# A change to a kernel

A Trainium2 kernel in raw Bass. Each change is traced through the code before it is run; then its result is given, and at the end why.

## The inputs

From the reference program:

~~~python
D_MODEL = 1024
BATCH = 1
SEQ = 512
DEPTH = 2
CTX_LEN = 256
GRID_W = 64
POOL_WINDOWS = (2, 4, 8, 16)
POOL_GROUPS = len(POOL_WINDOWS)
POOL_GROUP_DIM = D_MODEL // 8
POOL_DIM = POOL_GROUPS * POOL_GROUP_DIM
MLA_HEADS = 8
QK_NOPE = 64
QK_ROPE = 32
V_DIM = 64
Q_LORA = D_MODEL // 4
KV_LORA = D_MODEL // 8
QK_DIM = QK_NOPE + QK_ROPE
KV_OFF = POOL_DIM + Q_LORA
MIX_IN = POOL_DIM + Q_LORA + KV_LORA + QK_ROPE
MIX_OUT = POOL_DIM + MLA_HEADS * V_DIM
ROPE_THETA = 10000.0
Q_BLOCK = 128
CONV_WIDTH = 31
N_EXPERTS = 16
EXPERT_FF = D_MODEL
CAPACITY_FACTOR = 2
EPS = 1e-6
N_EVEN = (DEPTH + 1) // 2
N_ODD = DEPTH // 2
kernel_name = "hybrid_pool_mla_conformer_ecmoe_dit"
_drawn_inputs = setup_inputs
def setup_inputs(seed: int = 0) -> dict:
    key = jax.random.key(seed)
    ks = jax.random.split(key, 32)
    nrm = lambda k, shape, s: jax.random.normal(k, shape, jnp.float32) * s
    D, L = D_MODEL, DEPTH
    return {
        "x": nrm(ks[0], (BATCH, SEQ, D), 1.0),
        "c": nrm(ks[1], (BATCH, D), 1.0),
        "ctx": nrm(ks[2], (BATCH, CTX_LEN, D), 1.0),
        "c_ctx": nrm(ks[3], (D,), 1.0),
        "ada_w": nrm(ks[4], (L, D, 6 * D), 0.5 * D ** -0.5),
        "ada_b": nrm(ks[5], (L, 6 * D), 0.02),
        "norm1_g": 1.0 + nrm(ks[6], (L, D), 0.02),
        "norm2_g": 1.0 + nrm(ks[7], (L, D), 0.02),
        "mix_w_in": nrm(ks[8], (N_EVEN, D, MIX_IN), D ** -0.5),
        "pool_w": nrm(ks[9], (N_EVEN, POOL_GROUPS, POOL_GROUP_DIM, POOL_GROUP_DIM), POOL_GROUP_DIM ** -0.5),
        "pool_scale": 1.0 + nrm(ks[10], (N_EVEN, POOL_DIM), 0.1),
        "q_norm_g": 1.0 + nrm(ks[11], (N_EVEN, Q_LORA), 0.02),
        "kv_norm_g": 1.0 + nrm(ks[12], (N_EVEN, KV_LORA), 0.02),
        "w_uq": nrm(ks[13], (N_EVEN, Q_LORA, MLA_HEADS * QK_DIM), Q_LORA ** -0.5),
        "w_ukv": nrm(ks[14], (N_EVEN, KV_LORA, MLA_HEADS * (QK_NOPE + V_DIM)), KV_LORA ** -0.5),
        "mix_w_out": nrm(ks[15], (N_EVEN, MIX_OUT, D), MIX_OUT ** -0.5),
        "conv_w_pw1": nrm(ks[16], (N_ODD, D, 2 * D), D ** -0.5),
        "conv_b_pw1": nrm(ks[17], (N_ODD, 2 * D), 0.02),
        "conv_w_dw": nrm(ks[18], (N_ODD, CONV_WIDTH, D), CONV_WIDTH ** -0.5),
        "conv_b_dw": nrm(ks[19], (N_ODD, D), 0.02),
        "conv_ln_g": 1.0 + nrm(ks[20], (N_ODD, D), 0.02),
        "conv_ln_b": nrm(ks[21], (N_ODD, D), 0.02),
        "conv_w_pw2": nrm(ks[22], (N_ODD, D, D), D ** -0.5),
        "conv_b_pw2": nrm(ks[23], (N_ODD, D), 0.02),
        "router_w": nrm(ks[24], (L, D, N_EXPERTS), D ** -0.5),
        "exp_wg": nrm(ks[25], (L, N_EXPERTS, D, EXPERT_FF), D ** -0.5),
        "exp_wu": nrm(ks[26], (L, N_EXPERTS, D, EXPERT_FF), D ** -0.5),
        "exp_wd": nrm(ks[27], (L, N_EXPERTS, EXPERT_FF, D), EXPERT_FF ** -0.5),
        "final_g": 1.0 + nrm(ks[28], (D,), 0.02),
    }
def setup_inputs(seed=0):
    import zlib
    import numpy as np
    out = dict(_drawn_inputs(seed))
    spreads = {}
    factors = {'ctx': 6.266,
     'c_ctx': 2.984,
     'norm1_g': 8.0,
     'norm2_g': 6.322,
     'q_norm_g': 8.0,
     'kv_norm_g': 8.0,
     'conv_b_pw1': 28.027,
     'conv_b_dw': 26.583,
     'conv_ln_g': 37.239,
     'conv_ln_b': 53.746,
     'conv_b_pw2': 28.82,
     'final_g': 7.479}
    for name, (base, spread) in spreads.items():
        noise = np.random.default_rng([zlib.crc32(name.encode()), seed]).standard_normal(out[name].shape)
        drawn = base * np.exp(spread * noise) if base else spread * noise
        out[name] = __import__('jax').numpy.asarray(drawn.astype(out[name].dtype))
    for name, factor in factors.items():
        out[name] = (out[name] * factor).astype(out[name].dtype)
    return out
~~~

## The kernel

This version passes the check below. Parts that the changes do not touch are left out, as marked.

~~~python
import concourse.bass as bass
import numpy as np
from concourse import mybir
from contextlib import ExitStack
D = 1024
N = 512
NCTX = 256
T = N // 128
CT = NCTX // 128
KT = T + CT
K8 = D // 128
HEADS = 8
# ... lines 13 to 27 left out
EXPERTS = 16
PAIRS = EXPERTS // 2
CAP = 2 * N // EXPERTS
# ... lines 31 to 36 left out
WINDOWS = ((0, 98), (98, 98), (196, 98), (294, 75), (369, 98), (467, 45))
# ... lines 38 to 40 left out
def window_tiles(w):
    first, size = WINDOWS[w]
    lo, hi = max(first - HALO, 0), min(first + size + HALO, N)
# ... lines 44 to 58 left out
def conv_tables():
# ... lines 60 to 62 left out
    def rows(at):
        turn = angle * ((at[:, None] * wave) % 128)
        return np.cos(turn), np.sin(turn)
    tab = np.zeros((128, TAB_WORDS))
    for i, (w, t) in enumerate(WINDOW_PARTS):
        first, size = WINDOWS[w]
        at = t * 128 + np.arange(128) - (first - HALO)
# ... lines 70 to 80 left out
def conditioning(s):
    return [("ada", (2 * s,), "S"), ("ada", (2 * s + 1,), "S"), ("sel", (s, 0), "V"), ("sel", (s, 1), "V")]
def l0_items():
# ... lines 84 to 86 left out
    o += [("zlat", (4,), "V"), ("zlat", (5,), "V"), ("params", (), "V"), ("zpool", (3,), "S"), ("zlat", (0,), "V"),
          ("latT", (4,), "S"), ("zpool", (2,), "S"), ("latT", (5,), "S"), ("zlat", (1,), "V"), ("latT", (0,), "S"),
          ("zpool", (1,), "S"), ("zlat", (2,), "V"), ("latT", (1,), "S"), ("zpool", (0,), "S"), ("zlat", (3,), "V"),
          ("latT", (2,), "S"), ("poolw", (3,), "S"), ("poolw", (2,), "S"), ("poolw", (1,), "S"), ("latT", (3,), "S"),
          ("poolw", (0,), "S")]
    o += [("value", (k,), "VS"[k % 2]) for k in range(KT)]
    for s in range(2, EARLY):
        o += conditioning(s)[2:]
    return o
# ... lines 96 to 115 stand in the diff
    return product_and_route("mix")
def conv_items():
    def pair(kind, i):
        return [(kind, (i, 0), "V"), (kind, (i, 1), "V")]
    def turn(t):
        return [("h1T", (t, 0), "V"), ("h1T", (t, 1), "S")]
    def swish(w):
        return [("lnT", (w, 0), "S"), ("lnT", (w, 1), "S")]
    def glu(t, n):
        return ("pwg", (t, n), "V"), ("pwa", (t, n), "V")
    spec = [("spec", (i, h), "S") for i in range(2) for h in range(2)]
    o = turn(0) + spec
    g, a = glu(0, 0)
    o += [g] + turn(1) + [a] + turn(2)
    g, a = glu(0, 1)
    o += [g, a] + turn(3)
# ... lines 132 to 140 left out
    o += [("pw2", (0, 0), "V")] + swish(3) + pair("inv", 4) + pair("fwd", 5)
    o += [("pw2", (0, 1), "V")] + pair("inv", 5) + swish(4) + [("pw2", (1, 0), "V")] + swish(5)
# ... lines 143 to 147 left out
def place(layer, kind, *args):
    return PLACES[(layer == 1, kind, args)]
# ... lines 150 to 152 left out
def drains(engine, through):
    return sum(e == engine for _, _, e in ITEMS[:through + 1])
# ... lines 155 to 172 left out
def last_use(g):
    name, i = ORDER[g]
    if name == "ada":
        return place(int(i >= 2 * SECTIONS - 2), "ada", i)
    if name == "pw1":
        return place(1, ("pwg", "pwa")[i % 2], T - 1, i // 2)
    return {"mixin": place(0, "zlat", T - 1), "mixout": place(0, "mix", T - 1, i),
            "pw2": place(1, "pw2", T - 1, i)}[name]
class Chain:
    def __init__(self, eng, sem):
        self.eng, self.sem, self.n = eng, sem, 0
    def __call__(self, ins):
        self.n += 1
        ins.then_inc(self.sem, 1)
        self.eng.wait_ge(self.sem, self.n)
def build(nc, x_in, c_in, ctx_in, cctx_in, ada_w, ada_b, norm1_g, norm2_g, mix_w_in, pool_w, pool_scale,
# ... lines 189 to 195 left out
    with stack:
        def sb(name, shape):
            return stack.enter_context(nc.sbuf_tensor(name, shape, fp32))
        def sem(name):
            return stack.enter_context(nc.semaphore(name))
        ring = sb("ring", [128, SLOTS, SLOT_WORDS])
        x = sb("x", [128, T, D])
        xn = sb("xn", [128, T, D])
        hT = sb("hT", [128, K8, N])
        ident = sb("ident", [128, 128])[:, :]
        ones = sb("ones", [128, 128])
        minus_half = sb("minus_half", [128, 1])
        cond_raw = sb("cond_raw", [128, 2, K8])
        cond = sb("cond", [128, K8, 32])
        ada_bias = sb("ada_bias", [128, 2, 6, K8])
        ng = sb("ng", [128, 2, 2, K8])
        cols = sb("cols", [128, 2, 6, 2, K8])
        amp = sb("amp", [128, 2, 2, 2, K8])
        router = sb("router", [128, 2, K8, EXPERTS])
        shift_parts = sb("shift_parts", [128, K8, EXPERTS])
        shift_sums = sb("shift_sums", [128, EXPERTS])
        shift_row = sb("shift_row", [128, EXPERTS])
        ranked_mark = sb("ranked_mark", [128, 1])
        g1_row = sb("g1_row", [128, D])
        g2_row = sb("g2_row", [128, D])
        vecT = sb("vecT", [128, VEC_ROWS])
        lng, lnb = (vecT[:, i * K8:(i + 1) * K8] for i in range(2))
        pscale, qg, kvg = vecT[:, 16:20], vecT[:, 20:22], vecT[:, 22:23]
        ssq = sb("ssq", [128, 22])
        ms = sb("ms", [128, 22])
        rstd = sb("rstd", [128, 22])
        lat_ssq = sb("lat_ssq", [128, KT, 2])
        lat_ms = sb("lat_ms", [128, KT, 2])
        lat_rstd = sb("lat_rstd", [128, KT, 2])
        ada_rows = sb("ada_rows", [128, 2, N])
        ARENA = 11450
        arena = sb("arena", [128, ARENA])
        def carver(at):
            here = [at]
            def cut(*shape):
# ... lines 236 to 238 left out
                v = arena[:, here[0]:here[0] + words]
                here[0] += words
                assert here[0] <= ARENA, here[0]
# ... lines 242 to 251 left out
        hcT = arena[:, 0:K8 * NCTX].rearrange("p (k n) -> p k n", k=K8)
# ... lines 253 to 259 left out
        maxima, biases, sums, recips = (head_cols[:, i, :] for i in range(4))
# ... lines 261 to 275 left out
        catT = hT
        hT_flat = hT[:, :, :].rearrange("p a b -> p (a b)")
# ... lines 278 to 282 left out
        assert T * N + 2 * LROW <= T * KT * 128
# ... lines 284 to 294 left out
        spare = [cut(SLOT_WORDS), hT[:, :, :].rearrange("p a b -> p (a b)")]
        spare_parts = [xn_flat[:, 2 * D:4 * D], g1_row[:, :], ada_rows[:, :, :].rearrange("p a b -> p (a b)")]
        ROUTE = ARENA - 224
        assert spare[0].offset + SLOT_WORDS <= arena[:, ROUTE:].offset
        cut = carver(ROUTE)
        aff = cut(T, EXPERTS)
        shifted = cut(T, EXPERTS)
# ... lines 302 to 305 left out
        affT = cut(N // 2)
# ... lines 307 to 313 left out
        LISTS = 32 + EXPERTS
        assert token_row.offset + CAP <= token_iota.offset
# ... lines 316 to 319 left out
        pw1_rows = cut(2, D)
        dwb_row = cut(D)
        tab = cut(TAB_WORDS)
        ln_stats = cut(2, 6)
        ln_mv = cut(2)
        ln_ms = cut(1)
        ln_rstd = cut(1)
        assert ln_rstd.offset + 1 <= arena[:, ROUTE:].offset
# ... lines 328 to 333 stand in the diff
        gates_dram = [[nc.dram_tensor(f"gates{l}{s}", (D,), fp32, kind="Internal").ap() for s in (2, 5)]
                      for l in range(2)]
        xn_dram = [nc.dram_tensor(f"xn_rows{i}", (N, D), fp32, kind="Internal").ap() for i in range(2)]
        PS = stack.enter_context(nc.psum_tensor("PS", [128, 8, N], fp32))
        first_bias_in = sem("first_bias_in")
        edges_in, pads_set, pooled = map(sem, ("edges_in", "pads_set", "pooled"))
        pool_rows_in, early_sum = sem("pool_rows_in"), sem("early_sum")
        cond_in, consts_in, params_in, small_in, attn_w_in = map(
            sem, ("cond_in", "consts_in", "params_in", "small_in", "attn_w_in"))
        x_arrived = [sem(f"x_arrived{t}") for t in range(T)]
        ctx_arrived = [sem(f"ctx_arrived{t}") for t in range(CT)]
        modulated_v, modulated_s = sem("modulated_v"), sem("modulated_s")
        slot_in = [sem(f"slot_in{q}") for q in range(SLOTS)]
        spare_in = [sem(f"spare_in{i}") for i in range(3)]
        moe_used = sem("moe_used")
        ones_set, cond_ready, filled, drained_v, drained_s = map(
            sem, ("ones_set", "cond_ready", "filled", "drained_v", "drained_s"))
        drained = {"V": drained_v, "S": drained_s}
        v_chain, p_chain = sem("v_chain"), sem("p_chain")
        ssq_ready, rstd_ready, xn_ready, x_updated = map(sem, ("ssq_ready", "rstd_ready", "xn_ready", "x_updated"))
        cols_ready, gates_saved, g1_in, g2_in = map(sem, ("cols_ready", "gates_saved", "g1_in", "g2_in"))
        late_filled, late_rows, late_turned, late_summed, late_added, section_summed = map(
            sem, ("late_filled", "late_rows", "late_turned", "late_summed", "late_added", "section_summed"))
        lat_ssq_ready, lat_rstd_ready = sem("lat_ssq_ready"), sem("lat_rstd_ready")
        q_staged, k_staged, v_staged, q_projected, k_projected, q_nope_done, k_nope_done, q_rope_done = map(
            sem, ("q_staged", "k_staged", "v_staged", "q_projected", "k_projected", "q_nope_done", "k_nope_done",
                  "q_rope_done"))
        max_step, scores_ready, bias_ready, exp_done, recip_done, exp_scaled, pT_ready, pT_drained, o_ready, o_done = map(
            sem, ("max_step", "scores_ready", "bias_ready", "exp_done", "recip_done", "exp_scaled", "pT_ready",
                  "pT_drained", "o_ready", "o_done"))
        odd_keys_set = sem("odd_keys_set")
        aff_exp_done, aff_ready, slots_ready = map(sem, ("aff_exp_done", "aff_ready", "slots_ready"))
        shift_ready, ranked = sem("shift_ready"), sem("ranked")
        xn_saved, iota_set, hot_built, xs_filled, xs_drained_v, xs_drained_s = map(
            sem, ("xn_saved", "iota_set", "hot_built", "xs_filled", "xs_drained_v", "xs_drained_s"))
        rows_in = [sem(f"rows_in{i}") for i in range(2)]
        silu_done, act_done, aT_filled, aT_drained_v, aT_drained_s, y_done, scat_filled, scat_added = map(
            sem, ("silu_done", "act_done", "aT_filled", "aT_drained_v", "aT_drained_s", "y_done", "scat_filled",
                  "scat_added"))
        tables_in, sig_done, ln_stats_done, ln_rstd_done, ln_ready, bias_in, bias_added = map(
            sem, ("tables_in", "sig_done", "ln_stats_done", "ln_rstd_done", "ln_ready", "bias_in", "bias_added"))
        final_in, out_ready, out_done = sem("final_in"), sem("out_ready"), sem("out_done")
# ... lines 376 to 382 left out
        def _(sp):
            sp.dma_start(cond_raw[:, 0, :], column(c_in[0, :])).then_inc(cond_in, 16)
            sp.dma_start(cond_raw[:, 1, :], column(cctx_in)).then_inc(cond_in, 16)
            sp.dma_start(ident, small_tab[:, 0:128]).then_inc(consts_in, 16)
            def slot_free(g):
# ... lines 388 to 396 left out
                else:
                    sp.wait_ge(filled, last_use(before) + 1)
            def load(g, parts):
                assert len(parts) == 1
# ... lines 401 to 427 left out
            assert at == VEC_ROWS
# ... lines 429 to 443 left out
            for l in range(2):
                sp.dma_start(router[:, l, :, :], router_w[l, :, :].rearrange("(p k) e -> p k e", k=K8))                  .then_inc(small_in, 16)
# ... lines 446 to 459 left out
                    sp.dma_start(dst, rows).then_inc(arrived, 16)
                    return
                sp.dma_start(spare_parts[0], rows[:, 0:2 * D]).then_inc(arrived, 16)
                for i in range(2):
                    sp.dma_start(spare_parts[1 + i], rows[:, (2 + i) * D:(3 + i) * D]).then_inc(arrived, 16)
            def spare_free(l, i):
                if i == 0 and l == 0:
                    sp.wait_ge(o_done, HEADS)
# ... lines 468 to 474 stand in the diff
                    sp.wait_ge(drained_v, drains("V", place(l, "sel", SECTIONS - 2 + l, 1)))
                    sp.wait_ge(rows_in[0], 16 * (PAIRS // 2 * l + 1))
            def load_spare(l, n, i):
                load_granule(l, n // 12, n % 12, (*spare, None)[i], spare_in[i])
            def load_slot(l, n):
                g = GRANULE[(f"moe{l}", n)]
                slot_free(g)
                load_granule(l, n // 12, n % 12, slot(g), slot_in[g % SLOTS])
# ... lines 483 to 549 left out
        def _(pe):
# ... lines 551 to 554 left out
            def drained_through(n, engines="VS"):
                for e in engines:
                    if drains(e, n):
                        pe.wait_ge(drained[e], drains(e, n))
# ... lines 559 to 586 left out
            def fill(n):
# ... lines 588 to 590 left out
                if before is not None:
                    e = ITEMS[before][2]
                    pe.wait_ge(drained[e], drains(e, before))
# ... lines 594 to 597 left out
                elif kind == "ada":
# ... lines 599 to 601 left out
                    if b in (0, 2):
                        beside, other = bank_of(n + 1)
                        if other is not None:
                            pe.wait_ge(drained[ITEMS[other][2]], drains(ITEMS[other][2], other))
# ... lines 606 to 619 left out
                elif kind == "sel":
                    drained_through(n - 1, "S")
# ... lines 622 to 637 left out
                elif kind in ("zlat", "zpool"):
                    t = args[0]
                    first = 4 if t < T else 0
                    a, b = (POOL, MIX_IN) if t < T else (POOL + QL, MIX_IN)
                    for i, k in enumerate(range(K8) if t < T else (0, 2, 1, 3, 4, 6, 5, 7)):
# ... lines 643 to 646 left out
                        if t == LAT_ORDER[0] or (kind, t) == ("zpool", T - 1):
                            pe.wait_ge(modulated_v if by_v else modulated_s, first + order + 1)
                        if kind == "zpool":
                            w = slot(G_MIXIN + k // 4)[:, (k % 4) * MIX_IN + t * 128:(k % 4) * MIX_IN + (t + 1) * 128]
                            last = nc.tensor.matmul(B, w, hT[:, k, :], start=i == 0, stop=i == K8 - 1)
                            continue
                        w = slot(G_MIXIN + k // 4)[:, (k % 4) * MIX_IN + a:(k % 4) * MIX_IN + b]
                        h = hT[:, k, t * 128:(t + 1) * 128] if t < T else hcT[:, k, (t - T) * 128:(t - T + 1) * 128]
                        last = nc.tensor.matmul(B[:, 0:b - a], h, w, start=i == 0, stop=i == K8 - 1)
                elif kind == "latT":
                    t = args[0]
                    pe.wait_ge(drained_v, drains("V", place(0, "zlat", t)))
                    if t == LAT_ORDER[0]:
                        pe.wait_ge(drained_v, drains("V", place(0, "params")))
# ... lines 661 to 671 left out
                elif kind == "value":
                    kt = args[0]
                    drained_through(place(0, "latT", 3), "S")
# ... lines 675 to 682 left out
                elif kind in ("hT", "h1T"):
                    t, half = args
                    if kind == "hT":
                        pe.wait_ge(x_updated, 8 * l + 2 * t + 2)
                    else:
                        pe.wait_ge(xn_ready, NORM[("n1", 1)] + t + 1)
                    rows = x if kind == "hT" else xn
                    for i in range(4):
                        last = transpose(B[:, i * 128:(i + 1) * 128], rows[:, t, 4 * half + i::K8])
# ... lines 692 to 703 stand in the diff
                        last = transpose(B[0:EXPERTS, i * 128:(i + 1) * 128], aff[:, 2 * args[0] + i, :])
                elif kind == "slotT":
                    pe.wait_ge(ranked, 1 + l)
                    keep_warm(2)
                    pe.wait_ge(slots_ready, 1 + l)
                    for i, row in enumerate((token_row, gates)):
                        for e in range(2):
                            last = nc.tensor.matmul(B[64 * e:64 * e + 64, i * PAIRS:(i + 1) * PAIRS], row[0:EXPERTS, :],
                                                    ident[0:EXPERTS, e:EXPERTS:2], start=True, stop=True)
# ... lines 713 to 717 left out
                elif kind in ("pwg", "pwa"):
                    t, c = args
                    drained_through(place(1, "h1T", t, 1))
# ... lines 721 to 723 left out
                    for k in range(K8):
                        last = nc.tensor.matmul(B, hT[:, k, t * 128:(t + 1) * 128], w[:, k, :],
                                                start=k == 0, stop=k == K8 - 1)
                elif kind == "fwd":
                    w, h = args
                    tiles = window_tiles(w)
                    pe.wait_ge(drained_v, drains("V", place(1, "pwa", tiles[-1], h)))
# ... lines 731 to 734 left out
                elif kind == "inv":
                    w, h = args
                    size = WINDOWS[w][1]
                    pe.wait_ge(drained_v, drains("V", place(1, "fwd", w, h)))
# ... lines 739 to 748 left out
                elif kind == "pw2":
                    t, half = args
                    wait_granule(G_PW2 + half)
                    ends = [w for w, (first, size) in enumerate(WINDOWS) if first < (t + 1) * 128]
                    pe.wait_ge(drained_s, drains("S", place(1, "lnT", ends[-1], 1)))
                    for k in range(K8):
                        w = slot(G_PW2 + half)[:, k * N:(k + 1) * N]
                        last = nc.tensor.matmul(B, hT[:, k, t * 128:(t + 1) * 128], w, start=k == 0, stop=k == K8 - 1)
                last.then_inc(filled, 1)
# ... lines 758 to 761 left out
            S = [PS[:, 2 * b:2 * b + 2, :].rearrange("p a b -> p (a b)") for b in range(2)]
# ... lines 763 to 773 left out
            def project_keys(j):
# ... lines 775 to 777 left out
                nc.tensor.matmul(S[0][:, 0:512], wk_stage, kvT[:, 0:512], start=True, stop=True)
# ... lines 779 to 790 left out
            def turn(h, qt):
                pe.wait_ge(exp_scaled, 4 * h + qt + 1)
                if not (isinstance(h, int) and h == 0 and qt == 0):
                    pe.wait_ge(pT_drained, 4 * h + qt)
                for k in range(KT):
                    last = transpose(PT[:, k * 128:(k + 1) * 128], exps[:, qt % 2, k * 128:(k + 1) * 128])
                last.then_inc(pT_ready, 1)
# ... lines 798 to 933 left out
            def pair(l, j, odd):
                g = j + PAIRS * l
                first, last_pair = (isinstance(j, int) and j == i for i in (0, PAIRS - 1))
# ... lines 937 to 973 left out
        def _(act_e):
            sc = nc.scalar
            def square(m, source, junk):
                sc.activation(junk, source, ACT.Square, accum_out=ssq[:, m:m + 1]).then_inc(ssq_ready, 1)
# ... lines 978 to 986 left out
            def drain(n):
# ... lines 988 to 990 left out
                if engine == "S":
                    act_e.wait_ge(filled, n + 1)
                    if drains("S", n - 1):
                        act_e.wait_ge(drained_s, drains("S", n - 1))
                if kind == "zlat":
                    t = args[0]
                    act_e.wait_ge(filled, n + 1)
# ... lines 998 to 1000 left out
                    if t < T:
                        sc.activation(lat_junk[:, 0:QL], B[:, 0:QL], ACT.Square, accum_out=lat_ssq[:, t, 0:1])
                        off = QL
                    sc.activation(lat_junk2, B[:, off:off + KVL], ACT.Square, accum_out=lat_ssq[:, t, 1:2])\
# ... lines 1005 to 1012 left out
                if kind == "logit":
                    t = args[0]
                    act_e.wait_ge(drained_v, drains("V", n))
                    sc.activation(shifted[:, t, :], shifted[:, t, :], ACT.Exp, accum_out=aff_cols[:, 1, t:t + 1])\
# ... lines 1017 to 1019 left out
                if kind == "pwg":
                    t, c = args
                    act_e.wait_ge(drained_v, drains("V", n))
                    sig = ada_rows[:, c, :]
                    sc.activation(sig, sig, ACT.Sigmoid).then_inc(sig_done, 1)
                    return
                if kind == "sel" and args in ((2, 1), (SECTIONS - 1, 1)):
                    act_e.wait_ge(drained_v, drains("V", n))
                    save_gate(*((0, 2) if args[0] == 2 else (1, 5)))
                    return
                if kind == "sel" and args == (1, 1):
                    act_e.wait_ge(drained_v, drains("V", n))
                    act_e.wait_ge(drained_s, drains("S", n))
                    for k in (2, 3, 6, 7):
                        sc.activation(hcT[:, k, :], hcT[:, k, :], ACT.Identity, bias=cols[:, 0, 0, 1, k:k + 1],
                                      scale=amp[:, 0, 0, 1, k:k + 1]).then_inc(modulated_s, 1)
                    for k in range(1, K8, 2):
                        sc.activation(hT[:, k, :], hT[:, k, :], ACT.Identity, bias=cols[:, 0, 0, 0, k:k + 1],
                                      scale=amp[:, 0, 0, 0, k:k + 1]).then_inc(modulated_s, 1)
                    return
                if engine != "S":
                    return
                if kind == "ada":
                    last = sc.activation(ada_rows[:, args[0] % 2, :], B, ACT.Copy)
                elif kind == "xT":
                    last = sc.activation(hT[:, args[0], :], B, ACT.Copy)
                elif kind == "cT":
                    k = 2 * args[0]
                    last = sc.activation(hcT[:, k:k + 2, :], B.rearrange("p (k n) -> p k n", k=2), ACT.Copy)
                elif kind == "zpool":
# ... lines 1050 to 1052 left out
                    last = sc.activation(u_padded[:, g % 2, 8:8 + N], B, ACT.Copy)
                elif kind == "latT":
                    t = args[0]
                    act_e.wait_ge(attn_w_in, 16 * 4)
                    if t < T:
                        for i in range(2):
                            sc.activation(qlatT[:, i, t * 128:(t + 1) * 128], B[:, i * 128:(i + 1) * 128], ACT.Copy,
                                          scale=qg[:, i:i + 1])
                    at = (t - T if t >= T else CT + t) * 128
                    sc.activation(kvT[:, at:at + 128], B[:, 256:384], ACT.Copy, scale=kvg[:, 0:1])
                    last = sc.activation(kT[64:128, at:at + 128], B[0:64, 384:512], ACT.Copy)
                elif kind == "poolw":
                    last = sc.activation(catT[:, args[0], :], B, ACT.Copy, scale=pscale[:, args[0]:args[0] + 1])
                elif kind == "value":
                    last = sc.activation(values[:, args[0], :], B, ACT.Copy)
                elif kind in ("hT", "h1T"):
                    t, half = args
                    if kind == "hT":
                        last = sc.activation(hT[:, 4 * half:4 * half + 4, t * 128:(t + 1) * 128],
                                             B.rearrange("p (k n) -> p k n", k=4), ACT.Copy)
                    else:
                        act_e.wait_ge(cols_ready, 1)
                        for i in range(4):
                            k = 4 * half + i
# ... lines 1077 to 1082 stand in the diff
                    i, h = args
                    last = sc.activation(spectra[:, i, h * N:(h + 1) * N], B, ACT.Copy)
                elif kind == "lnT":
                    w, i = args
                    first, size = WINDOWS[w]
                    for q in range(4):
                        k = 4 * i + q
                        last = sc.activation(hT[:, k, first:first + size], B[:, 128 * q:128 * q + size], ACT.Silu,
                                             bias=lnb[:, k:k + 1], scale=lng[:, k:k + 1])
                last.then_inc(drained_s, 1)
            act_e.wait_ge(cond_in, 32)
            for v in range(2):
                sc.activation(cond[:, :, 16 * v:16 * v + 16], cond_raw[:, v, :].unsqueeze(2).to_broadcast([128, K8, 16]),
# ... lines 1096 to 1106 left out
            S = [PS[:, 2 * b:2 * b + 2, :].rearrange("p a b -> p (a b)") for b in range(2)]
            def queries(h):
# ... lines 1109 to 1111 left out
                sc.activation(qT[0:NOPE, :], PS[0:NOPE, 7, :], ACT.Copy).then_inc(q_nope_done, 1)
            def two_keys(j):
# ... lines 1114 to 1116 left out
                for odd in range(2):
                    sc.activation(keys[odd][0:NOPE, :], S[0][64 * odd:64 * odd + NOPE, 0:768], ACT.Copy)\
                      .then_inc(k_nope_done, 1)
            def output(j, odd):
                act_e.wait_ge(o_ready, 2 * j + odd + 1)
                for i in range(2):
                    last = sc.activation(hT_flat[64 * odd:64 * odd + VD, bass.ds(j * N + (4 * N + 256 * i), 256)],
                                         PS[64 * i:64 * i + VD, 6, 0:256], ACT.Copy)
                last.then_inc(o_done, 1)
            def late_rows_out(h, b):
                act_e.wait_ge(late_filled, 2 * h + b + 1)
                sc.activation(ada_rows[:, b, :], PS[:, 7, :], ACT.Copy).then_inc(late_rows, 1)
            def head(j, odd, first, more, late):
                h = 2 * j + odd
                for qt in range(T):
# ... lines 1132 to 1134 left out
                    if not (first and qt < 2):
                        act_e.wait_ge(pT_ready, 4 * h + qt - 1)
                    sc.activation(exps[:, qt % 2, :], S[qt % 2][:, 0:768], ACT.Exp, bias=biases[:, qt:qt + 1],
# ... lines 1138 to 1140 left out
                    if qt == 2 and not first:
# ... lines 1142 to 1144 left out
            def two_heads(j, first=False, more=True):
                head(j, 0, first, True, more)
# ... lines 1147 to 1149 left out
            act_e.wait_ge(drained_s, drains("S", len(L0) - 1))
            sc.activation(kT_odd[64:128, :], kT[64:128, :], ACT.Copy).then_inc(odd_keys_set, 1)
            act_e.wait_ge(filled, place(0, "sel", 3, 1) + 1)
# ... lines 1153 to 1155 left out
            two_heads(0, first=True)
# ... lines 1157 to 1174 left out
            def pair(l, j, more):
                g = j + PAIRS * l
                act_e.wait_ge(moe_used, g * 12 + 4)
                for half in range(2):
                    sc.activation(silu_g[:, half, :], PS[:, half, :], ACT.Silu).then_inc(silu_done, 1)
# ... lines 1180 to 1205 left out
        def _(dve):
            v = nc.vector
            chain = Chain(dve, v_chain)
# ... lines 1209 to 1227 left out
            def residual(l, t, half, B):
# ... lines 1229 to 1232 left out
                dve.wait_ge(drained_v, drains("V", place(l, "pw2" if l else "mix", t, half)))
# ... lines 1234 to 1244 left out
            def choose(l):
                dve.wait_ge(drained_s, drains("S", place(l, "affT", 0)))
                rounds = CAP // 8
                src = affT[0:LISTS, :]
                for r in range(rounds):
# ... lines 1250 to 1256 left out
                    else:
                        v.tensor_copy(far_best[0:EXPERTS, :], best[32:LISTS, ::-1]).then_inc(v_chain, 1)
                    v.max_index(best_at[0:LISTS, 8 * r:8 * r + 8], top, src).then_inc(v_chain, 1)
                    chain.n += 2
                    dve.wait_ge(v_chain, chain.n)
# ... lines 1262 to 1264 left out
                v.tensor_tensor(take, far_best[0:EXPERTS, :], near_best, ALU.is_gt).then_inc(v_chain, 1)
                v.tensor_scalar(far, best_at[32:LISTS, ::-1], float(N // 2), None, ALU.add).then_inc(v_chain, 1)
                v.tensor_copy(to, near_at).then_inc(v_chain, 1)
                v.tensor_tensor(gates[0:EXPERTS, :], far_best[0:EXPERTS, :], near_best, ALU.max).then_inc(v_chain, 1)
                chain.n += 4
                dve.wait_ge(v_chain, chain.n)
                chain(v.tensor_tensor(far, far, to, ALU.subtract))
                chain(v.tensor_tensor(far, far, take, ALU.mult))
                v.tensor_tensor(to, to, far, ALU.add).then_inc(slots_ready, 1)
# ... lines 1274 to 1276 left out
            def early_terms(b, k0, k1):
# ... lines 1278 to 1281 left out
                if (b, k0) == (4, 0):
                    dve.wait_ge(cond_ready, 2)
                    dve.wait_ge(filled, place(0, "sel", 1, 1) + 1)
                for k in range(k0, k1):
# ... lines 1286 to 1288 left out
                    else:
                        dve.wait_ge(early_sum, K8 * (b - 4) + k)
                        v.scalar_tensor_tensor(acc, w, cond[:, k, 0:1], acc, ALU.mult, ALU.add).then_inc(early_sum, 1)
            def window_means(g):
# ... lines 1293 to 1296 left out
                dve.wait_ge(drained_s, drains("S", place(0, "zpool", g)))
# ... lines 1298 to 1312 left out
            def drain(n):
# ... lines 1314 to 1318 left out
                dve.wait_ge(filled, n + 1)
                if n:
                    dve.wait_ge(drained_v, drains("V", n - 1))
                if kind == "params":
                    last = v.tensor_copy(vecT[:, :], B[:, 0:VEC_ROWS])
                elif kind == "sel":
# ... lines 1325 to 1337 left out
                    dve.wait_ge(drained_v, drains("V", n))
                    if s == 1:
                        for i, ks in ((1, (0, 1, 4, 5)), (0, range(0, K8, 2))):
                            for k in ks:
                                part = (hT, hcT)[i][:, k, :]
                                v.tensor_scalar(part, part, amp[:, 0, 0, i, k:k + 1], cols[:, 0, 0, i, k:k + 1],
                                                ALU.mult, ALU.add).then_inc(modulated_v, 1)
# ... lines 1345 to 1350 left out
                elif kind == "zlat":
# ... lines 1352 to 1355 left out
                    if seq >= 2:
                        dve.wait_ge(filled, place(0, "latT", LAT_ORDER[seq - 2]) + 1)
# ... lines 1358 to 1398 left out
                elif kind == "affT":
                    v.tensor_copy(affT[32:LISTS, :], B[0:EXPERTS, 0:N // 2]).then_inc(drained_v, 1)
                    dve.wait_ge(drained_v, drains("V", n))
# ... lines 1402 to 1439 left out
                elif kind == "fwd":
                    w, h = args
                    if w:
                        dve.wait_ge(filled, place(1, "inv", w - 1, h) + 1)
                    else:
                        dve.wait_ge(drained_s, drains("S", place(1, "spec", 1, 1)))
# ... lines 1446 to 1448 left out
                elif kind == "inv":
                    w, h = args
                    size = WINDOWS[w][1]
                    if w >= 2:
                        dve.wait_ge(filled, place(1, "lnT", w - 2, 1) + 1)
# ... lines 1454 to 1456 left out
                    chain(v.tensor_tensor(y[:, h * N:(h + 1) * N], B[0:size, :], dwb_row[0:size, h * N:(h + 1) * N],
                                          ALU.add))
                    v.bn_stats(ln_stats[0:size, h, :], y[:, h * N:(h + 1) * N]).then_inc(drained_v, 1)
                    if h == 1:
                        dve.wait_ge(drained_v, drains("V", n))
# ... lines 1462 to 1464 left out
                        v.tensor_scalar(y, y, ln_mv[0:size, 0:1], ln_rstd[0:size, :], ALU.subtract, ALU.mult)\
# ... lines 1466 to 1481 left out
            S = [PS[:, 2 * b:2 * b + 2, :].rearrange("p a b -> p (a b)") for b in range(2)]
# ... lines 1483 to 1500 left out
            def head(h, first, more, late):
                for qt in range(T):
# ... lines 1503 to 1506 left out
                    if qt == 0 and not first:
                        turned(h - 1, 2)
                    dve.wait_ge(scores_ready, unit + 1)
                    v.reduce_max(maxima[:, qt:qt + 1], S[qt % 2][:, 0:768], AX.X).then_inc(max_step, 1)
# ... lines 1511 to 1516 left out
                    if qt:
                        divide(h, qt - 1)
                    if late and qt == 3:
                        dve.wait_ge(section_summed, h + 1)
                        section_bias(h + EARLY).then_inc(late_added, 1)
                    if qt and not (first and qt < 2):
                        turned(*((h, qt - 2) if qt > 1 else (h - 1, qt + 2)))
                if more:
                    rotate(h + 1)
                divide(h, 3)
            dve.wait_ge(small_in, 16 * 6)
            rotate(0)
            head(0, True, True, True)
            with dve.Fori(1, LATE, 1) as h:
                head(h, False, True, True)
            head(HEADS - 2, False, True, False)
            head(HEADS - 1, False, False, False)
            turned(HEADS - 1, 2)
            turned(HEADS - 1, 3)
            dve.wait_ge(late_added, LATE)
            chain(amplitude(0, 1))
            fold_router(0)
            for n in range(len(L0), IN_L1):
                drain(n)
            def gathered(l, g):
                dve.wait_ge(xs_filled, g * 2 + 1)
                for k in range(4):
                    last = v.tensor_scalar(xsT[:, k, :], PS[:, 0, k * 128:(k + 1) * 128], amp[:, l, 1, 0, k:k + 1],
                                           cols[:, l, 3, 0, k:k + 1], ALU.mult, ALU.add)
                last.then_inc(xs_drained_v, 1)
            def scattered(g, tiles=range(T)):
                for i in range(2 * tiles[0], 2 * tiles[-1] + 2):
                    dve.wait_ge(scat_filled, g * 8 + i + 1)
                    part = x[:, i // 2, (i % 2) * N:(i % 2 + 1) * N]
                    v.tensor_tensor(part, part, PS[:, 6 + i % 2, :], ALU.add).then_inc(scat_added, 1)
# ... lines 1552 to 1559 left out
            def pair(l, j, first, more):
                g = j + PAIRS * l
                if not first:
# ... lines 1563 to 1588 left out
            dve.wait_ge(drained_v, drains("V", IN_L1 - 1))
# ... lines 1590 to 1594 left out
            dve.wait_ge(drained_v, drains("V", len(ITEMS) - 1))
# ... lines 1596 to 1603 left out
        def _(pool):
            p = nc.gpsimd
            chain = Chain(pool, p_chain)
# ... lines 1607 to 1613 left out
            pool.wait_ge(filled, place(0, "cT", K8 // 2 - 1) + 1)
# ... lines 1615 to 1640 left out
            def stage_two_heads(j):
# ... lines 1642 to 1646 left out
                if isinstance(j, int):
                    pool.wait_ge(drained_v, drains("V", len(L0) - 1))
                    pool.wait_ge(drained_s, drains("S", len(L0) - 1))
# ... lines 1650 to 1656 left out
            def gather_rows(l):
# ... lines 1658 to 1660 left out
                pool.wait_ge(drained_v, drains("V", place(l, "slotT")))
# ... lines 1662 to 1676 left out
            for t in range(T):
                p.tensor_tensor(x[:, t, :], x[:, t, :], bias_row, ALU.add).then_inc(bias_added, 1)
# ... lines 1679 to 1728 left out
    arrays, args = {}, []
# ... lines 1730 to 1736 left out
~~~

## The check

Each version is built for the chip and then run in the instruction-level simulator with its race detector on. The run must end, and the outputs must be finite and agree with the reference within bounds. A version can fail by a data race, a semaphore race, a deadlock, NaN or inf, wrong values, a read of memory that it has not written, or a refusal by the build. The simulator fills memory that was never written with NaN and refuses most reads of bytes that still belong to an earlier tile.

## Change 1, to the kernel above

~~~diff
--- before.py
+++ after.py
@@ -96,20 +96,23 @@
 SUMMED = {("params", ()): ((4, 0, 4),), ("zlat", (0,)): ((4, 4, 8),), ("zlat", (1,)): ((5, 0, 8),),
           ("zlat", (2,)): ((6, 0, 8),), ("zlat", (3,)): ((7, 0, 8),)}
 def product_and_route(kind):
+    def turn(t):
+        return [("hT", (t, 0), "V"), ("hT", (t, 1), "S")]
     o = []
     for t in range(T):
         o += [(kind, (t, 0), "V")]
+        if t:
+            o += turn(t - 1)
+        if t == 1:
+            o += [("shift", (), "V")]
+        if t >= 2:
+            o += [("logit", (t - 2,), "V")]
+        o += [(kind, (t, 1), "V")]
         if t == T - 1:
             o += [("affT", (0,), "S")]
         if t:
-            o += [("hT", (t - 1, 0), "V"), ("hT", (t - 1, 1), "S")]
-        o += [(kind, (t, 1), "V")]
-        if t == 1:
-            o += [("shift", (), "V")]
-        if t:
-            o += [("logit", (t - 1,), "V")]
-    o += [("hT", (T - 1, 0), "V"), ("hT", (T - 1, 1), "S"), ("logit", (T - 1,), "V")]
-    o += [("affT", (1,), "V")]
+            o += [("logT", (t - 1,), "S")]
+    o += turn(T - 1) + [("logit", (T - 2,), "V"), ("logT", (T - 1,), "S"), ("logit", (T - 1,), "V"), ("affT", (1,), "V")]
     ada, sel = (conditioning(EARLY + LATE + (kind == "pw2"))[i:i + 2] for i in (0, 2))
     return o + ada + [("slotT", (), "V")] + sel
 def mix_items():
@@ -328,6 +331,9 @@
         assert pw1_rows.offset >= spare[0].offset
         dw_rows = ada_rows[:, :, :].rearrange("p a b -> p (a b)")
         bias_row = y_win[:, 1, :]
+        logits_at = 10900
+        assert ln_rstd.offset + 1 <= logits_at and logits_at + 256 <= ROUTE
+        logit_rows = arena[:, logits_at:logits_at + 256].rearrange("p (a b) -> p a b", a=2)
         best_at = stack.enter_context(nc.sbuf_tensor("best_at", [128, CAP], mybir.dt.uint32))
         token_at = stack.enter_context(nc.sbuf_tensor("token_at", [128, PAIRS], mybir.dt.uint32))
         xs_rows = [xn[:, i, :] for i in range(2)]
@@ -468,7 +474,7 @@
                 elif i == 0:
                     sp.wait_ge(drained_v, drains("V", place(1, "inv", len(WINDOWS) - 1, 1)))
                 elif i == 1:
-                    sp.wait_ge(filled, place(l, "logit", T - 1) + 1)
+                    sp.wait_ge(filled, place(l, "logT", T - 1) + 1)
                 else:
                     sp.wait_ge(xn_saved, 16 * T * (l + 1))
                     sp.wait_ge(x_updated, 8 * l + 8)
@@ -692,12 +698,20 @@
                 elif kind == "shift":
                     pe.wait_ge(shift_ready, 1 + l)
                     last = nc.tensor.matmul(B[:, 0:EXPERTS], ones[:, :], shift_sums[:, :], start=True, stop=True)
-                elif kind == "logit":
+                elif kind == "logT":
                     t = args[0]
                     drained_through(place(l, "hT", t, 1))
                     for k in range(K8):
-                        last = nc.tensor.matmul(B[:, 0:EXPERTS], hT[:, k, t * 128:(t + 1) * 128],
-                                                router[:, int(l), k, :], start=k == 0, stop=k == K8 - 1)
+                        r = 32 * (k % 4)
+                        last = nc.tensor.matmul(B[r:r + EXPERTS, 0:128], router[:, int(l), k, :],
+                                                hT[:, k, t * 128:(t + 1) * 128], start=k < 4, stop=k >= 4)
+                elif kind == "logit":
+                    t = args[0]
+                    pe.wait_ge(drained_s, drains("S", place(l, "logT", t)))
+                    for i in range(4):
+                        r = 32 * i
+                        last = nc.tensor.matmul(B[:, 0:EXPERTS], logit_rows[r:r + EXPERTS, t % 2, :],
+                                                ident[r:r + EXPERTS, r:r + EXPERTS], start=i == 0, stop=i == 3)
                 elif kind == "affT":
                     pe.wait_ge(aff_ready, T * l + 2 * args[0] + 2)
                     for i in range(2):
@@ -1077,6 +1091,11 @@
                             last = sc.activation(hT[:, k, t * 128:(t + 1) * 128], B[:, i * 128:(i + 1) * 128],
                                                  ACT.Identity, bias=cols[:, 1, 0, 0, k:k + 1],
                                                  scale=amp[:, 1, 0, 0, k:k + 1])
+                elif kind == "logT":
+                    t = args[0]
+                    if t >= 2:
+                        act_e.wait_ge(filled, place(l, "logit", t - 2) + 1)
+                    last = sc.activation(logit_rows[:, t % 2, :], B[:, 0:128], ACT.Copy)
                 elif kind == "affT":
                     last = sc.activation(affT[0:EXPERTS, :], B[0:EXPERTS, 0:N // 2], ACT.Copy)
                 elif kind == "spec":
~~~

### Trace

1. The diff, hunk by hunk.
- `product_and_route`: new item order, new `logT` items drained by S, and `shift` one item earlier.
- `logit_rows`: arena words 10900 to 11155, as [128, 2, 128].
- `spare_free` for `i == 1`: waits on `logT` instead of `logit`.
- PE: `logT` writes four 16-row strips of a bank. `logit` becomes four K=16 matmuls against `ident`.
- ACT: a `logT` drain that copies `B[:, 0:128]` into `logit_rows[:, t % 2, :]`.

2. The order for T=4, with k for the product:
- t=0: k00, k01.
- t=1: k10, hT0 (two items), shift, k11, logT0.
- t=2: k20, hT1 (two), logit0, k21, logT1.
- t=3: k30, hT2 (two), logit1, k31, affT0, logT2.
- Tail: hT3 (two), logit2, logT3, logit3, affT1.

Each `logT t` follows `hT t`, and each `logit t` follows `logT t`. affT0 waits for `aff_ready` at T*l+2, which needs logits 0 and 1. Both precede it. affT1 waits for T*l+4 and follows logit3.

3. Does `hT t` still find its rows? It waits for `x_updated` at 8l+2t+2. For t=0 that is two updates, from k00 and k01, both earlier. For t=3 it is eight, and k31 precedes it. No product moved behind a transpose that needs it.

4. `conv_items` already emits pw2(0,0), pw2(0,1) and pw2(1,0) before its omitted tail. The first three items of `product_and_route` are the same three before and after the change. A splice that drops them would be unaffected, but the splice line is left out. `shift` needs `shift_ready` at 1+l, and its layer 1 producer is left out too. For layer 0, `fold_router(0)` stands before `drain(len(L0))` on DVE, so that wait is met.

5. `logT` by hand. k=0..3 give r=0, 32, 64, 96 with `start=k < 4`. k=4..7 return to the same strips with `stop=k >= 4`. Does the start at r=32 clear the bits at r=0? The Trainium skill (PSUM) says a first matmul clears the bank only over the 32-partition quadrants that it writes. M=16 at 32i touches one quadrant, so four groups coexist. Strip i holds chunks k=i and k=i+4 and all eight are covered. Stationary `router[:, l, k, :]` is [128, 16] and moving hT is [128, 128], so the output is [16, 128]. The shapes are legal and the starts match column tiles.

6. The drain reads all 128 partitions, while rows 16 to 31 of each quadrant are not written by this item. Are they NaN? Attention and `ada` wrote full-height banks earlier, for example `PS[:, 7, :]` and the `S` pairs. The exact bank of `logT` rests on `bank_of`, left out. Whatever those rows hold goes only into the same rows of `logit_rows`, and `logit` reads only `r:r+EXPERTS`. Junk rows never enter a product.

7. `logit` by hand. Stationary `logit_rows[r:r+16, t % 2, :]` is [16, 128], and moving `ident[r:r+16, r:r+16]` is a 16×16 identity. The result is [128, 16], starting at i=0 and accumulating three more. The sum of four strips is the full contraction in tokens by experts, as before. Both operands are SBUF fp32 at the same start partition, with starts 0, 32, 64 and 96.

8. Those four use different row groups and write one bank in every quadrant. The Trainium skill (PSUM) warns that TensorE writes from different row tiles into one bank × quadrant can collide, with error 1004 at four or more fp32 columns. Here there are sixteen. Does anything order them? They are issued back to back with no wait between. This is a real hazard on silicon. It concerns two instructions of one queue, and matmuls start and complete in program order by the TensorE page, so the accumulation values are ordered. Whether the simulator models the same-engine row-tile conflict is not shown; this stays an open risk.

9. `logit_rows` hazards. ACT writes slot t%2: t=0 slot 0, t=1 slot 1. t=2 waits for `filled` past logit0, and t=3 past logit1. PE reads after `drained_s` covers `logT t`. At t=3, logit1 precedes logT3 in the list, so there is no cycle. Reuse in layer 1 also lies behind layer 0's logits: ACT waits for `filled` at its own item, and PE fills in order.

10. ACT stalls at each `logit` hook on `drained_v`, DVE waits for `filled`, and PE waits for an earlier S drain. At the tail, ACT processes logT3 before the logit3 hook. PE's logit2 needs logT2, drained before hT3's S half. All edges point backward in the item list.

11. Space. ROUTE = 11450 − 224 = 11226, and 10900 + 256 = 11156 fits under it. Could `spare[0]`, already loading in layer 0 after `o_done`, cover 10900? SLOT_WORDS is at least 4096, from pw2's 8 × 512. `pw1_rows` starts at or after `spare[0]`, followed by 3072 words of rows, TAB_WORDS and 16 words, ending at or before 10900 by the new assert. A 4096-word spare then ends at most at 10900 + 1008 − TAB_WORDS. The windows with a 15-wide halo give nine parts; at 128 columns each the table is at least 1152 words, so the spare ends below 10900. TAB_WORDS itself is left out.

12. `spare[1]` is hT. Its last routing reader is now `logT` T−1, and the wait names `place(l, "logT", T - 1) + 1`. `logit` no longer touches hT, so the changed wait matches the moved read.

13. Four extra items per layer shift later indices. The waits shown use `place` and `drains`, which recompute. `bank_of` and the handoff into the fixed MoE banks are left out, so nothing printed breaks there.

14. Forecast: orders, counts, values and space close on the printed lines. The riskiest new access is the four-row-tile accumulation in `logit`; matmul program order gives it the right sum, though the hardware warning remains. The new `logit_rows` reuse is closed by `act_e.wait_ge(filled, place(l, "logit", t - 2) + 1)`. A pass is the likelier result, with a PSUM conflict report as the main alternative.

Verdict before the run: it passes the check (chance of passing: 62 in 100).

### Result

The version failed with a data race.

~~~text
PsumBankConflict: PSUM bank conflict (core 0): PE WRITE(PS) and the earlier PE WRITE(PS) both use PSUM bank 5, partitions 0-31, and nothing orders them: the earlier instruction is PE instruction #815 and engine PE is only synchronized with PE instructions through #798. PSUM collision: two Tensor Engine matmuls from different row tiles (stationary operands at SBUF partitions 0 and 32, tiling mode 32x128) write the same PSUM bank quadrant (partitions 0-127 and 0-127) without ordering. The PE array runs different row tiles of one tiling mode concurrently; on trn2 this is NRT error 1004 (PSUM_COLLISION) at 4 or more fp32 columns per matmul and silently wrong sums at 1-2 columns.
Prior Instruction I-1602 :  PE Matmult wait:S[drained_s]>=29 out=[dt.float32@PS_set+2560:[[4096, 128], [1, 16]]] in=[dt.float32@ident_set:[[128, 16], [1, 16]], dt.float32@arena_set+10900:[[11450, 16], [1, 128]]] start_tensor_calc=True stop_tensor_calc=False tile_size=(32, 128) tile_position=(0, 0) 
Current Instruction I-1603 :  PE Matmult out=[dt.float32@PS_set+2560:[[4096, 128], [1, 16]]] in=[dt.float32@ident_set+4128:[[128, 16], [1, 16]], dt.float32@arena_set+377300:[[11450, 16], [1, 128]]] start_tensor_calc=False stop_tensor_calc=False tile_size=(32, 128) tile_position=(32, 0) 
~~~

## Trying a fix

Step 8 found this fault: PE #815 (I-1603, row tile 32) is `logit` with i=1, unordered against I-1602 (row tile 0) in bank 5. Every `logit` needs a completed-write wait between successive strips; a PE `Chain` keeps the strips and admits no junk rows.

~~~diff
--- before.py
+++ after.py
@@ -371,4 +371,5 @@
         aff_exp_done, aff_ready, slots_ready = map(sem, ("aff_exp_done", "aff_ready", "slots_ready"))
         shift_ready, ranked = sem("shift_ready"), sem("ranked")
+        logit_strips = sem("logit_strips")
         xn_saved, iota_set, hot_built, xs_filled, xs_drained_v, xs_drained_s = map(
             sem, ("xn_saved", "iota_set", "hot_built", "xs_filled", "xs_drained_v", "xs_drained_s"))
@@ -555,4 +556,5 @@
         @block.tensor
         def _(pe):
+            strip_chain = Chain(pe, logit_strips)
             def wait_granule(g):
                 pe.wait_ge(slot_in[g % SLOTS], arrivals(g))
@@ -710,4 +712,6 @@
                     pe.wait_ge(drained_s, drains("S", place(l, "logT", t)))
                     for i in range(4):
+                        if i:
+                            strip_chain(last)
                         r = 32 * i
                         last = nc.tensor.matmul(B[:, 0:EXPERTS], logit_rows[r:r + EXPERTS, t % 2, :],
~~~

Each of the first three strips now signals its completion and PE waits before the next one writes the bank; the fourth still signals `filled`. Counts rise by three per item, to 24 over both layers, on one engine in order, so no cycle arises. The remaining risk is a second fault hidden behind the first: left-out users of arena words 10900 to 11155, `bank_of`, or the earlier `shift` in layer 1. A pass is likelier. Chance of passing: 73 in 100.

The patched version passed the check.

The try misread one number: in the message #815 is the earlier instruction, I-1602 (`i=0`, row tile 0), and I-1603 (`i=1`, row tile 32) is the write that nothing orders after it. The run confirms that the three waits per `logit` order the strips and that no second failure shows; the patched version was not run on a chip. The patch cures the fault: `logT` and the strip sum stay, and only the overlap of the four row tiles is given up. Another place to mend is the operands: full-height `logit_rows` against `ident[:, r:r + EXPERTS]` would use one row tile, provided that the rows between the strips, copied from PSUM rows that `logT` does not write, are finite.

## Why change 1 failed

The deciding rule is in the message and in the Trainium skill's PSUM page: different row tiles of one tiling mode may not write one bank × quadrant unsynchronised, and queue order does not separate them. Before the change, `logit` contracted `hT[:, k, t * 128:(t + 1) * 128]` over all 128 partitions, so every matmul of the sum used the same row tile.

A chip would be harmed: the page measured error 1004 at 4 or more columns, and here there are 16. This kernel's own chip run: not run.

The trace in hindsight. Step 8 named the hazard, then discounted it: "matmuls start and complete in program order by the TensorE page, so the accumulation values are ordered". Ordered starts and ends do not keep the streams apart; that page's row tiling section has different row groups running concurrently, about 4 ns apart at the start. The PSUM rule cited in the same step has no exemption for one queue. Step 8 left open whether the simulator models a same-engine row-tile conflict; the run shows that it does. The printed `r = 32 * i` beside an unchanged `B[:, 0:EXPERTS]` sufficed.

Step 14 repeated the error with "matmul program order gives it the right sum" and ranked a certain conflict below a pass.

Of the deciding steps, 3, 5 and 6 hold.

To carry over. When matmuls from different row tiles of one tiling mode write the same PSUM bank and quadrant, whether or not they accumulate or share columns, treat each such pair as unordered unless a wait that covers the earlier one's completion or an explicit drain separates them; TensorE program order does not close it.
